# A change to a kernel

A Trainium2 kernel in raw Bass. Each change is traced through the code before it is run; then its result is given, and at the end why.

## The inputs

From the reference program:

~~~python
D_MODEL = 1024
BATCH = 1
SEQ = 512
DEPTH = 2
N_MIXERS = 3
HEAD_DIM = 64
DIFF_HEADS = D_MODEL // (2 * HEAD_DIM)
ATTN_QBLOCK = 128
DIL_HEADS = D_MODEL // HEAD_DIM
DIL_PATTERNS = ((128, 1), (512, 4), (2048, 16))
DIL_QBLOCK = 64
RWKV_HEADS = D_MODEL // HEAD_DIM
DECAY_LORA = 64
AAA_LORA = 64
GATE_LORA = 128
MEM_LEN = 256
XATT_HEADS = 4
D_FF = 2816
CONV_WIDTH = 3
ALPHA = (2 * DEPTH) ** 0.25
BETA = (8 * DEPTH) ** -0.25
LN_EPS = 1e-5
GN_EPS = 64e-5
NEG_INF = -1e30
N_A = len(range(0, DEPTH, N_MIXERS))
N_B = len(range(1, DEPTH, N_MIXERS))
N_C = len(range(2, DEPTH, N_MIXERS))
DEPTH_2 = 1
CHUNK = 64
GLA_HEADS = 4
GLA_DK = 64
GLA_DV = 128
GLA_GATE_RANK = 16
GLA_TAU = 16.0
ATT_HEADS = 8
ATT_DH = 64
IDX_HEADS = 8
IDX_DH = 32
TOPK_MAX = 256
Q_BLOCK = CHUNK
REL_BUCKETS = 32
REL_MAX_DIST = 128
N_GROUPS = 4
EXPERTS_PER_GROUP = 8
N_EXPERTS = N_GROUPS * EXPERTS_PER_GROUP
EXPERT_TOPK = 2
D_EXPERT = 128
EPS = 1e-6
GLA_QK_W = GLA_HEADS * GLA_DK
def setup_inputs(seed=0):
    out = dict(first_inputs(seed))
    for name, value in second_inputs(seed + 1).items():
        if name != "x":
            out[name + "_2"] = value
    return out
def setup_inputs(seed=0):
    import zlib
    import numpy as np
    out = dict(_drawn_inputs(seed))
    spreads = {}
    factors = {'diff_lambda': 5.7,
     'diff_subln': 3.174,
     'ffn_conv_b': 3.189,
     'g_gla_2': 10.674,
     'g_q_2': 8.0,
     'g_k_2': 8.0,
     'b_rg_2': 26.809,
     'b_re_2': 17.576,
     'rel_bias_2': 4.168,
     'g_ffn_2': 2.86}
    for name, (base, spread) in spreads.items():
        noise = np.random.default_rng([zlib.crc32(name.encode()), seed]).standard_normal(out[name].shape)
        drawn = base * np.exp(spread * noise) if base else spread * noise
        out[name] = jnp.asarray(drawn.astype(out[name].dtype))
    for name, factor in factors.items():
        out[name] = (out[name] * factor).astype(out[name].dtype)
    return out
~~~

## The kernel

This version passes the check below. Parts that the changes do not touch are left out, as marked.

~~~python
import math
from contextlib import ExitStack
import numpy as np
import concourse.bass as bass
from concourse import mybir
F32 = mybir.dt.float32
F32R = mybir.dt.float32r
I32 = mybir.dt.int32
ALU = mybir.AluOpType
ACT = mybir.ActivationFunctionType
AX_X = mybir.AxisListType.X
P = 128
T = 512
TT = T // P
# ... lines 15 to 19 left out
UC = 256
# ... lines 21 to 35 left out
DIFF_SLOPES = [2.0 ** -(h + 1) for h in range(DIFF_H)]
SLOPES = [2.0 ** (-8.0 * (h + 1) / DIL_H) for h in range(DIL_H)]
# ... lines 38 to 42 left out
class Lin:
    def __init__(self, base, step=0, reg=None):
        self.base, self.step, self.reg = base, step, reg
    def __add__(self, k):
        return Lin(self.base + k, self.step, self.reg)
    def __mul__(self, k):
        return Lin(self.base * k, self.step * k, self.reg)
    def half(self):
        assert self.step % 2 == 0
        return Lin(self.base // 2, self.step // 2, self.reg)
    @property
    def v(self):
        return self.base if self.reg is None or self.step == 0 else self.reg * self.step + self.base
    def at(self):
        return slice(self.base, self.base + 1) if self.reg is None or self.step == 0 else bass.ds(self.v, 1)
# ... lines 58 to 94 left out
def program(nc, a, out):
    with ExitStack() as ctx:
        base = (nc.sbuf_base + 31) // 32 * 32
        def at(name, kb, shape, dt=F32):
            return nc.alloc_sbuf_tensor_at(name, shape, dt, offset=base + int(kb * 1024))
# ... lines 100 to 102 left out
        xh = at("xh", 16, [P, KC, T], F32R)
        xl = at("xl", 32, [P, KC, T], F32R)
# ... lines 105 to 120 left out
        A0 = 146
# ... lines 122 to 145 left out
        x_k = at("x_k", A0 + 24, [P, KC, M])
        x_v = at("x_v", A0 + 32, [P, 2, D])
        x_q = at("x_q", 114, [P, KC, T])
        next_v = at("next_v", 110, [P, 2, 2, UC])
        x_pt = at("x_pt", A0 + 40, [P, 8, T])
        x_e = [at(f"x_e{n}", kb, [P, 4 * M]) for n, kb in enumerate((A0, A0 + 4, 106, 110))]
        f_c = at("f_c", A0, [P, 2, T])
        f_g = at("f_g", A0 + 4, [P, 2, T])
        f_y = at("f_y", A0 + 24, [P, 2, T])
        i_q = at("i_q", A0, [P, 2, T])
        i_k = at("i_k", A0 + 4, [P, T])
        i_mask_of = at("i_mask_of", A0 + 9, [P, TT * (TT + 1) // 2 * P])
        s_k = at("s_k", A0 + 14, [P, TT, T])
        s_q = at("s_q", A0 + 22, [P, TT, T])
        q_n4 = at("q_n4", A0 + 38, [P, 2, TT, T])
        s_v = at("s_v", A0 + 30, [P, TT, T])
        g_q = at("g_q", A0 + 38, [P, 2, T])
        g_k = at("g_k", A0 + 42, [P, TT, UC])
        g_v = at("g_v", A0 + 46, [P, TT, T])
        g_r = at("g_r", A0 + 30, [P, TT, T])
        g_a = at("g_a", 138, [P, TT, UC])
        g_d = at("g_d", 200, [P, TT, UC])
        g_dec = at("g_dec", 204, [P, 2, 8])
        walpha = at("walpha", 205, [P, UC])
        sm_t = at("sm_t", A0 + 14, [P, T])
        e_z = at("e_z", A0, [P, KC, T])
        e_tok = at("e_tok", A0 + 16, [P, TT, D])
        rt_t = at("rt_t", 110, [36, T])
        route = at("route", 112, [P, ROUTE])
        m_lg = at("m_lg", A0 + 48, [P, TT, 36])
        m_rb = at("m_rb", A0 + 48.75, [P, 36])
        m_tmp = at("m_tmp", A0 + 49, [P, TT, GROUPS, PER_GROUP])
        m_e = at("m_e", A0 + 49.5, [P, 5, TT, PER_GROUP])
        m_g = at("m_g", A0 + 50.25, [P, 16, TT])
        m_oh = at("m_oh", A0 + 50.5, [P, 3, TT, GROUPS])
        p_w = at("p_w", A0 + 50.75, [P, 192])
        p_row = at("p_row", A0 + 51.5, [P, TT], I32)
        p_group = at("p_group", A0 + 51.75, [P, 3], I32)
        e_cw = at("e_cw", A0 + 52, [P, TILES, PER_GROUP + 1])
# ... lines 185 to 213 left out
        i_r = at("i_r", 142, [P, 2, T])
        ps = ctx.enter_context(nc.psum_tensor("ps", [P, 8, T], F32))
# ... lines 216 to 243 left out
        U_QI, U_SM, U_QA, U_KA, U_VA, U_RA, U_QB, U_KB, U_VB, U_GA, U_GB, U_BR, U_OUT, U_RT = (
# ... lines 245 to 249 left out
        drained = [sem("drained0"), sem("drained1")]
# ... lines 251 to 270 left out
        sm_done, wi_tr, wi_s, i_qk, i_relu, i_acc, i_cut, i_mask, i_edge = (
            sem(n) for n in ("sm_done", "wi_tr", "wi_s", "i_qk", "i_relu", "i_acc", "i_cut",
# ... lines 273 to 286 left out
        e_hi, e_lo, e_done, e_xtr, e_xhi, e_xlo, e_silu, e_prod, e_htr, e_hhi, e_hlo = (
            sem("e_" + n) for n in ("hi", "lo", "done", "xtr", "xhi", "xlo", "silu", "prod", "htr", "hhi", "hlo"))
# ... lines 289 to 295 left out
        def dil_units(pg, j):
# ... lines 297 to 301 left out
            group = pg // 2 + 1
            if pg % 2 == 0:
                return [(Lin(U_ATT[1] + first), None, 0, group)]
            return [(Lin(U_ATT[1] + first + k), None, k + 1, group) for k in range(2)]
# ... lines 306 to 365 left out
        def emptied(eng, u):
            eng.wait_ge(drained[slot_of(u)], (u.half() * 2 + 2).v)
# ... lines 368 to 383 left out
        def _(sp):
# ... lines 385 to 454 left out
            def dil_load(u, pg, p, group):
                if group is None:
                    pair(u, lqkv, 3 * p * D + pg * P, (3 * p + 1) * D + pg * P)
                else:
                    square(u, lqkv, (3 * p + 2) * D + group * UC)
            for n, unit in enumerate(dil_first()):
                dil_load(*unit)
# ... lines 462 to 470 left out
            for pg, j in DIL_STEPS:
                for unit in dil_units(pg, j):
                    dil_load(*unit)
# ... lines 474 to 479 left out
            square(Lin(U_QA), w_in, C_QA)
# ... lines 481 to 484 left out
            square(Lin(U_KA), w_in, C_KA)
# ... lines 486 to 494 left out
            for n, (u, col) in enumerate(((U_QB, C_QB), (U_KB, C_KB), (U_VB, C_VB))):
# ... lines 496 to 525 left out
            def expert_weights(v, group):
                kind, g, half = EXPERT_UNITS[v]
                m, first = v % RAWS, group * PER_GROUP + g % PAIRS * 2
# ... lines 529 to 640 left out
        def _(act):
            def high(u, n=UC):
                s = slot_of(u)
                if u.step == 0 and u.base >= UNITS:
                    return
                act.wait_ge(raw_in[s], (u.half() * 32 + 32).v)
                if u.base >= 2:
                    act.wait_ge(chunk_done, (u * 2 + -2).v)
                act.activation(wh[:, s, 0:4, 0:n], raw[:, s, 0:4, 0:n], ACT.Copy).then_inc(hi_done, 1)
                act.activation(wh[:, s, 4:8, 0:n], raw[:, s, 4:8, 0:n], ACT.Copy).then_inc(hi_done, 1)
            def bank(j):
                return ps[:, j]
            def done(u, j):
                act.wait_ge(chunk_done, (u * 2 + (j + 1)).v)
            def copy_half(u, j, dst, func=ACT.Copy, scale=1.0):
                done(u, j)
                act.activation(dst(j), bank(j), func, scale=scale).then_inc(drained[slot_of(u)], 1)
            def copy_out(u, dst, func=ACT.Copy, scale=1.0):
                copy_half(u, 0, dst, func, scale)
                high(u + 2)
                copy_half(u, 1, dst, func, scale)
# ... lines 662 to 664 left out
            for c in range(KC):
                act.wait_ge(rows_landed[c // 2], 16)
                act.activation(xh[:, c], X[:, c], ACT.Copy).then_inc(xh_ready, 1)
                if c == 1:
                    high(Lin(0))
            high(Lin(1))
# ... lines 671 to 673 left out
            act.activation(subln8, par[:, 0, R_SUBLN:R_SUBLN + 1], ACT.Copy, scale=1 - LAMBDA_INIT)
# ... lines 675 to 680 left out
            def diff_store(u, role, j):
                g = u.base // 3
                copy_half(u, j, lambda j: (d_q, d_k)[role][:, g % 2, j],
                          scale=1.0 if role else 1 / DIFF_SLOPES[2 * g + j])
            def diff_exp(n):
# ... lines 686 to 689 left out
                for c in range(2):
                    act.activation((d_e, d_e1)[c][:, n % 3], d_t[:, b, c], ACT.Exp, bias=negm[:, b, c:c + 1],
                                   scale=0.125 * DIFF_SLOPES[h], accum_out=sums[:, b, c:c + 1]).then_inc(d_exp, 1)
# ... lines 693 to 699 left out
            def diff_head(h, stage):
# ... lines 701 to 708 left out
                elif stage == 1:
# ... lines 710 to 712 left out
                    act.activation(ps[:, 3], mean[:], ACT.Exp, scale=-0.5).then_inc(d_ln, 1)
                else:
                    act.wait_ge(d_on, h + 1)
                    act.activation(ps[:, 3], t2[:, 0], ACT.Copy, scale=subln8).then_inc(d_z, 1)
                    act.wait_ge(d_z, h + 1)
                    act.activation(ah[:, h], ps[:, 3], ACT.Copy).then_inc(ah_ready, 1)
            def diff_step(n):
                if n < DIFF_ITEMS:
                    diff_exp(n)
                    for u, role, q in diff_units(n):
                        if q == 1 and role < 2:
                            diff_store(u, role, 0)
                        if q == 3:
                            done(u, 1)
                            high(u + 2)
# ... lines 728 to 735 left out
            for u in range(3):
                if u < 2:
                    diff_store(Lin(u), u, 0)
                done(Lin(u), 1)
                high(Lin(u + 2))
# ... lines 741 to 747 left out
            def dil_project(u, pg, p, group):
                if group is None:
                    copy_half(u, 0, lambda j: l_q[:, pg % 2, p], scale=inv_slope[:, pg:pg + 1])
                    done(u, 1)
                    high(u + 2)
                    copy_half(u, 1, lambda j: l_k[:, pg % 2, p])
                else:
                    done(u, 1)
                    high(u + 2)
            def dil_exp(n, hd):
                m = n % 2
                act.wait_ge(l_negm, 2 * n + hd + 1)
                act.activation(l_e(n, hd), l_e(n, hd), ACT.Exp, bias=negm[:, hd, m:m + 1],
                               scale=0.125 * SLOPES[2 * (n // TT) + hd], accum_out=sums[:, hd, m:m + 1]
# ... lines 762 to 770 left out
            def dil_step(n, units):
# ... lines 772 to 785 left out
                for k, (u, pg, p, group) in enumerate(units):
                    if k == 0 and group is None:
                        copy_half(u, 0, lambda j: l_q[:, pg % 2, p], scale=inv_slope[:, pg:pg + 1])
                    if k == 0 and n >= 2:
                        dil_copy(n - 2, 2)
                    done(u, 1)
                    high(u + 2)
                    if group is None:
                        copy_half(u, 1, lambda j: l_k[:, pg % 2, p])
                if not units:
                    dil_copy(n - 2, 2)
            def next_values_high(half):
                def after(k):
                    u = Lin(U_NEXT_MV[2 * half + k])
                    done(u, 1)
                    high(u + 2)
                return after
            def norm(n, g_row, b_row=None, keep=False, memory=None, values=None):
# ... lines 804 to 818 left out
                act.activation(ps[:, RSTD], rstd[:], ACT.Exp, scale=-0.5).then_inc(ln_act, 1)
                for c in range(KC):
# ... lines 821 to 828 left out
                    if b_row is None:
                        act.activation(z, t2[:, c % 2], ACT.Copy, scale=par[:, 0, g_row + c:g_row + c + 1]
                                       ).then_inc(z_ready, 1)
                    else:
                        act.activation(by_class, as_u_j(t2[:, c % 2]), ACT.Identity,
                                       scale=par[:, 0, g_row + c:g_row + c + 1],
# ... lines 835 to 840 left out
                    else:
                        act.activation(xh[:, c], z, ACT.Copy).then_inc(xh_ready, 1)
# ... lines 843 to 847 left out
            def square_one(u, k, n, j):
                c = k * 2 + j
                act.wait_ge(drained[slot_of(u)], (u.half() * 2 + (j + 1)).v)
                act.wait_ge(acc_q_done, (c + KC * min(n, 6)).v)
                act.activation(t2[:, j:j + 1], X[:, c.at(), :], ACT.Square).then_inc(sq_done, 1)
            def residual(u0, n, early=None):
                def body(u, k):
                    square_one(u, k, n, 0)
                    done(u, 1)
                    high(u + 2)
# ... lines 858 to 863 left out
                done(Lin(u0 + 3), 1)
                high(Lin(u0 + 5))
            def skip(u, k):
                done(u, 1)
                high(u + 2)
# ... lines 869 to 873 left out
            def after_attention(layer):
                n0 = n = 3 * layer
                u0 = U_WO[layer]
                for k in range(2):
                    square_one(Lin(u0 + k), Lin(k), n, 0)
                    done(Lin(u0 + k), 1)
                    high(Lin(u0 + k + 2))
# ... lines 881 to 883 left out
                done(Lin(u0 + 2), 1)
                high(Lin(u0 + 4))
                square_one(Lin(u0 + 2), Lin(2), n, 1)
                squares(Lin(u0 + 3), Lin(3), n)
                done(Lin(u0 + 3), 1)
                high(Lin(u0 + 5))
                u0 = U_MEM[layer]
                def memory_unit(k):
                    u = Lin(u0 + k)
                    done(u, 0)
                    act.activation(x_k[:, 2 * k], bank(0)[:, 0:M], ACT.Copy).then_inc(drained[slot_of(u)], 1)
                    done(u, 1)
                    high(u + 2)
                    act.activation(x_k[:, 2 * k + 1], bank(1)[:, 0:M], ACT.Copy).then_inc(drained[slot_of(u)], 1)
                norm(n, R_LNG + 8 * n, R_LNB + 8 * n, memory=memory_unit)
                def queries(u, k):
                    for j in range(2):
                        done(u, j)
                        if j == 1:
                            high(u + 2)
                        act.activation(x_q[:, (k * 2 + j).at(), :], ps[:, j:j + 1],
                                       ACT.Copy).then_inc(drained[slot_of(u)], 1)
                over(act, U_MQ[layer], 4, queries)
                def cross_exp(i):
                    act.wait_ge(x_negm, TT * layer + i + 1)
                    for h in range(4):
                        at_ = 2048 + 1024 * (i % 2) + h * M
                        act.activation(x_e[i][:, h * M:(h + 1) * M], flat[:, at_:at_ + M], ACT.Exp,
                                       bias=negm[:, i % 2, h:h + 1], scale=1 / 16,
# ... lines 913 to 918 left out
                def values_out(k):
                    if layer == 0:
                        done(Lin(U_MV + k), 1)
                        high(Lin(U_MV + k + 2))
# ... lines 923 to 938 left out
                for part, width in enumerate(HIDDEN_PARTS):
                    def hidden(u, k):
# ... lines 941 to 943 left out
                        done(u, 0)
                        act.activation(f_c[:, b], bank(0), ACT.Identity, scale=w1, bias=bias).then_inc(f_cd, 1)
                        act.wait_ge(drained[s], (u.half() * 2 + 1).v)
                        act.activation(f_g[:, b], f_c[:, b], ACT.Gelu).then_inc(f_gd, 1)
                        done(u, 1)
                        high(u + 2)
                        act.wait_ge(drained[s], (u.half() * 2 + 2).v)
# ... lines 951 to 963 left out
            for unit in dil_first():
                dil_project(*unit)
            for n, (pg, j) in enumerate(DIL_STEPS):
                dil_step(n, dil_units(pg, j))
            for n in range(len(DIL_STEPS) - 2, len(DIL_STEPS)):
                for turn in range(3):
                    dil_copy(n, turn)
            dil_high(KC - 1)
            after_attention(1)
            norm(6, R_GMIX)
            def unit(u, dst, func=ACT.Copy, scale=1.0):
                copy_out(Lin(u), dst, func, scale)
            def pairs_of(x):
                return lambda j: x[:, 2 * j:2 * j + 2, :].rearrange("p t n -> p (t n)")
            unit(U_QI, lambda j: i_q[:, j])
            s = U_SM % 2
            done(Lin(U_SM), 0)
# ... lines 981 to 1000 stand in the diff
                    done(u, j)
                    if j == 1:
                        high(u + 2)
                    act.activation(g_v[:, 2 * j:2 * j + 2, k * UC:(k + 1) * UC],
                                   bank(j).rearrange("p (t n) -> p t n", t=2), ACT.Copy
                                   ).then_inc(drained[slot_of(u)], 1)
            for k in range(2):
                unit(U_RA + k, lambda j: g_r[:, 2 * k + j], ACT.Silu)
            exp_and_ln()
            for j in range(2):
                act.wait_ge(g_mm, j + 1)
                act.activation(pairs_of(g_d)(j), ps[:, 4 + j], ACT.Abs).then_inc(g_abs, 1)
            for j in range(2):
                act.wait_ge(g_abs, 1 + j)
                act.activation(pairs_of(g_d)(j), pairs_of(g_d)(j), ACT.Exp, scale=-1.0).then_inc(g_abs, 1)
            for j in range(2):
# ... lines 1017 to 1030 stand in the diff
                    act.wait_ge(g_ll, h - 1)
                act.activation(zz[:, h % 2], ps[:, 4 + h], ACT.Copy).then_inc(g_sq, 1)
                act.activation(t2[:, h % 2], ps[:, 4 + h], ACT.Square).then_inc(g_sq, 1)
            def gla_rstd(h):
                act.wait_ge(g_st_mm, h + 1)
                if h >= 1:
                    act.wait_ge(g_ln, 2 * h)
                act.activation(mean[:], ps[:, 4 + h], ACT.Ln, bias=eps_rms).then_inc(g_ln, 1)
                act.wait_ge(g_ln, 2 * h + 1)
                if h >= 1:
                    act.wait_ge(g_n, h)
                act.activation(rstd[:], mean[:], ACT.Exp, scale=-0.5).then_inc(g_ln, 1)
            def gla_high(h):
                act.wait_ge(g_y, h + 1)
                act.activation(gh[:, h], zz[:, h % 2], ACT.Copy).then_inc(g_hh, 1)
            gla_squares(0)
            gla_squares(1)
            act.wait_ge(g_o, TT)
# ... lines 1049 to 1057 stand in the diff
            def shared_values(k, j):
                u = Lin(U_VB + k)
                done(u, j)
# ... lines 1061 to 1077 stand in the diff
                shared_values(1, j)
            act.wait_ge(q_mm, 8)
            for n in (1, 0):
                act.activation(q_n4[:, n], ps[:, 4 - 4 * n:8 - 4 * n], ACT.Ln, bias=eps_rms).then_inc(q_ln, 1)
            for n in range(2):
                act.wait_ge(q_ln, 2 - n)
                act.activation(q_n4[:, n], q_n4[:, n], ACT.Exp, scale=-0.5).then_inc(q_ln, 1)
            def shared_exp(n, hd):
                w, m = P * (n % TT + 1), n % 2
                act.wait_ge(s_negm, 2 * n + hd + 1)
                act.activation(s_e(n, hd)[:, 0:w], s_e(n, hd)[:, 0:w], ACT.Exp, bias=negm[:, hd, m:m + 1], scale=0.125,
                               accum_out=sums[:, hd, m:m + 1]).then_inc(s_exp, 1)
            def shared_copy(n, hd):
                w = P * (n % TT + 1)
                act.wait_ge(s_tr, 2 * n + hd + 1)
                if n >= 1:
                    act.wait_ge(s_pv, n)
                act.activation(s_pt[:, hd, 0:w], ps[:, 6 + hd, 0:w], ACT.Copy).then_inc(s_ptr, 1)
            def gate_raw(u, k, j):
                done(u, j)
                if j == 1:
                    high(u + 2)
# ... lines 1100 to 1102 left out
                act.activation(dst, bank(j), ACT.Copy).then_inc(drained[slot_of(u)], 1)
            def gate(u, k, halves=range(2)):
                for j in halves:
                    done(u, j)
                    if j == 1:
                        high(u + 2, P if u.base + 2 >= U_BR else UC)
                    act.activation(gate_b[:, 2 * k + j], bank(j), ACT.Sigmoid).then_inc(drained[slot_of(u)], 1)
# ... lines 1110 to 1125 left out
            def gate_late(k):
                for j in range(2):
                    act.wait_ge(drained[(U_GA + k) % 2], (U_GA + k) // 2 * 2 + j + 1)
# ... lines 1129 to 1135 left out
            def branch(u, k, n=P):
                done(u, 1)
                high(u + 2, n)
                act.wait_ge(b_sum, (k + 1).v)
                act.activation(xh[:, k.at(), :], zz[:, k.base % 2:k.base % 2 + 1, :], ACT.Copy).then_inc(xh_ready, 1)
# ... lines 1141 to 1153 left out
            done(Lin(U_RT), 0)
# ... lines 1155 to 1200 left out
        def _(dve):
            def bank(j):
                return ps[:, j]
            def done(u, j):
                dve.wait_ge(chunk_done, (u * 2 + (j + 1)).v)
# ... lines 1206 to 1210 left out
            for c in range(KC):
                dve.wait_ge(xh_ready, c + 1)
                dve.tensor_tensor(xl[:, c], X[:, c], xh[:, c].bitcast(F32), ALU.subtract).then_inc(xl_ready, 1)
# ... lines 1214 to 1224 left out
            def diff_values(u, j):
                done(u, j)
                dve.tensor_copy(d_v[:, u.base // 3 % 2, 2 * j:2 * j + 2, :], bank(j).rearrange("p (t n) -> p t n", t=2)
                                ).then_inc(drained[slot_of(u)], 1)
# ... lines 1229 to 1275 left out
            def dil_values(u, p, group):
                for j in range(2):
                    done(u, j)
                    dve.tensor_copy(l_v[:, group % 2, p, 2 * j:2 * j + 2, :], bank(j).rearrange("p (t n) -> p t n", t=2)
                                    ).then_inc(drained[slot_of(u)], 1)
# ... lines 1281 to 1304 left out
            def dil_step(n, units):
# ... lines 1306 to 1312 left out
                for u, pg, p, group in units:
                    if group is not None:
                        dil_values(u, p, group)
# ... lines 1316 to 1319 left out
            def scale_input(c, r):
                x_hi, x_lo, out = xh[:, c.at(), :].bitcast(F32), xl[:, c.at(), :].bitcast(F32), X[:, c.at(), :]
# ... lines 1322 to 1327 left out
            def update(u, k, r=None, n=None):
# ... lines 1329 to 1332 left out
                for j in range(2):
# ... lines 1334 to 1337 left out
                    done(u, j)
                    if r == 3:
                        dve.tensor_tensor(by_class(xc), by_class(xc), classes(psum), ALU.add).then_inc(drained[s], 1)
                    else:
                        dve.tensor_tensor(xc, xc, psum, ALU.add).then_inc(drained[s], 1)
                    if n is not None and c.base < KC - 1:
                        last = c.base == KC - 2
                        if n < 6:
                            own(drained[s], u.half() * 2 + (j + 1))
# ... lines 1347 to 1356 left out
            def next_values_copy(half):
                def after(k):
# ... lines 1359 to 1361 left out
                    for j in range(2):
                        done(u, j)
                        dve.tensor_copy(next_v[:, j, k, :], bank(j)[:, 0:UC]).then_inc(drained[slot_of(u)], 1)
                return after
            def norm(n, rms=False, keep=False, values=None):
# ... lines 1367 to 1379 left out
                for c in range(KC + 1):
# ... lines 1381 to 1391 left out
                    if e >= 0 and not keep:
                        dve.wait_ge(xh_ready, KC * event + e + 1)
                        dve.tensor_tensor(xl[:, e], e_z[:, e] if n == 7 else ps[:, 2 + e % 2], xh[:, e].bitcast(F32),
                                          ALU.subtract).then_inc(xl_ready, 1)
            def after_attention(layer):
# ... lines 1397 to 1409 left out
                def cross_values(k):
# ... lines 1411 to 1413 left out
                    for j in range(2):
                        done(u, j)
                        dve.tensor_copy(x_v[:, j, k * UC:(k + 1) * UC], bank(j)[:, 0:UC]
                                        ).then_inc(drained[slot_of(u)], 1)
# ... lines 1418 to 1455 left out
                for part, width in enumerate(HIDDEN_PARTS):
                    def hidden(u, k):
# ... lines 1458 to 1462 left out
                        dve.scalar_tensor_tensor(out=f_c[:, b, 1:T], in0=bank(0)[:, 0:T - 1], scalar=w0,
                                                 in1=f_c[:, b, 1:T], op0=ALU.mult, op1=ALU.add).then_inc(f_left, 1)
                        own(f_left, F + 1)
                        dve.scalar_tensor_tensor(out=f_c[:, b, 0:T - 1], in0=bank(0)[:, 1:T], scalar=w2,
                                                 in1=f_c[:, b, 0:T - 1], op0=ALU.mult, op1=ALU.add
                                                 ).then_inc(drained[s], 1)
                        done(u, 1)
                        dve.wait_ge(f_gd, (F + 1).v)
                        dve.tensor_tensor(f_y[:, b], f_g[:, b], bank(1), ALU.mult).then_inc(drained[s], 1)
# ... lines 1472 to 1482 left out
            for u, pg, p, group in dil_first():
                if group is not None:
                    dil_values(u, p, group)
# ... lines 1486 to 1497 left out
            for m in range(8 * (TT - 1)):
                i, h = m // 8 + 1, m % 8
                w = P * (i + 1)
                dve.wait_ge(i_relu, m + 1)
                if h == 0:
                    dve.tensor_scalar(i_m(i, 0, w), i_r[:, m % 2, 0:w], wi_row[:, i, h:h + 1], None, ALU.mult
                                      ).then_inc(i_acc, 1)
                else:
                    own(i_acc, m)
                    dve.scalar_tensor_tensor(out=i_m(i, 0, w), in0=i_r[:, m % 2, 0:w], scalar=wi_row[:, i, h:h + 1],
                                             in1=i_m(i, 0, w), op0=ALU.mult, op1=ALU.add).then_inc(i_acc, 1)
                if h == 7:
                    own(i_acc, m + 1)
# ... lines 1511 to 1531 left out
            for j in range(2):
                dve.wait_ge(g_ex, j + 1)
                half = slice(2 * j, 2 * j + 2)
                dve.tensor_tensor(g_d[:, half, :], g_d[:, half, :], g_k[:, half, :], ALU.mult).then_inc(g_kd, 1)
# ... lines 1536 to 1547 left out
            def gla_scale(h):
# ... lines 1549 to 1552 left out
                dve.scalar_tensor_tensor(out=z, in0=z, scalar=par[:, 0, R_GGLA:R_GGLA + 1], in1=g_r[:, h],
# ... lines 1554 to 1562 left out
            for n in range(8):
                if n % 4 == 0:
                    dve.wait_ge(q_ln, 3 + n // 4)
                x, row = ((s_q, R_GQ), (s_k, R_GK))[n // 4]
# ... lines 1567 to 1596 left out
            def branch(u, k):
# ... lines 1598 to 1600 left out
                for j in range(2):
                    done(u, j)
                    dve.tensor_tensor(t2[:, j:j + 1], (gate_a, gate_b)[j][:, k.at(), :],
                                      ps[:, j:j + 1], ALU.mult).then_inc(drained[s], 1)
                own(drained[s], u.half() * 2 + 2)
                dve.tensor_tensor(zz[:, b], t2[:, 0], t2[:, 1], ALU.add).then_inc(b_sum, 1)
                dve.wait_ge(xh_ready, (k + (KC * MIXED + 1)).v)
                dve.tensor_tensor(xl[:, k.at(), :], zz[:, b:b + 1], xh[:, k.at(), :].bitcast(F32), ALU.subtract
# ... lines 1609 to 1621 left out
            done(Lin(U_RT), 1)
            dve.tensor_tensor(m_lg[:], bank(1)[:, 0:TT * 36].rearrange("p (t n) -> p t n", t=TT),
                              m_rb[:].unsqueeze(1).to_broadcast([P, TT, 36]), ALU.add).then_inc(drained[U_RT % 2], 1)
            own(drained[U_RT % 2], U_RT + 1)
            dve.sem_inc(drained[U_RT % 2], 1)
# ... lines 1627 to 1733 left out
            def sorted_low(tile, half):
                dve.wait_ge(e_xhi, 2 * tile + half + 1)
                c = slice(4 * half, 4 * half + 4)
# ... lines 1737 to 1751 left out
            def hidden_low(g):
                two = slice(g % PAIRS * 2, g % PAIRS * 2 + 2)
# ... lines 1754 to 1783 left out
        def _(pe):
            def begin(u):
                pe.wait_ge(lo_done, (u + 1).v)
                return slot_of(u)
            def free(u, j):
                if u.base >= 1:
                    before = u + -1
                    pe.wait_ge(drained[slot_of(before)], (before.half() * 2 + (j + 1)).v)
# ... lines 1792 to 1797 left out
            def columns(u, hi, lo, kcs=KC, width=T, ready=None, count=2):
                s = begin(u)
                def product(j, kc):
                    cols = slice(j * P, (j + 1) * P)
                    if kc == 0:
                        free(u, j)
                    mm = triple(ps[:, j, 0:width], wh[:, s, kc, cols], wl[:, s, kc, cols],
                                hi[:, kc], lo[:, kc], kc == 0, kc == kcs - 1)
                    if kc == kcs - 1:
                        mm.then_inc(chunk_done, 1)
                if ready:
                    for kc in range(kcs):
                        ready(kc)
                        for j in range(count):
                            product(j, kc)
                else:
                    for j in range(count):
                        for kc in range(kcs):
                            product(j, kc)
            def rows(u, hi, lo, tiles=TT, bank=0):
                s = begin(u)
                for t in range(tiles):
                    rows_of(u, s, t, hi, lo, TT // tiles, bank)
            def rows_of(u, s, t, hi, lo, halves=1, bank=0):
                j, side = (t // 2, t % 2) if halves == 1 else (t, 0)
                last = side == 2 - halves
                if side == 0 and bank == 0:
                    free(u, j)
                for kc in range(KC):
                    mm = triple(ps[:, bank + j, side * UC:(side + 1) * UC],
                                hi[:, kc, t * P:(t + 1) * P], lo[:, kc, t * P:(t + 1) * P], wh[:, s, kc], wl[:, s, kc],
                                kc == 0, kc == KC - 1)
                if last:
                    mm.then_inc(chunk_done, 1)
            def quarter(u, group, q):
                s = slot_of(u)
                if q == 0:
                    begin(u)
                if group is not None:
                    rows_of(u, s, q, xh, xl)
                    return
                j = q // 2
                cols = slice(j * P, (j + 1) * P)
                if q % 2 == 0:
                    free(u, j)
                for kc in range(4 * (q % 2), 4 * (q % 2) + 4):
                    mm = triple(ps[:, j], wh[:, s, kc, cols], wl[:, s, kc, cols], xh[:, kc], xl[:, kc],
                                kc == 0, kc == KC - 1)
                if q % 2:
                    mm.then_inc(chunk_done, 1)
            def split_ready(event):
                return lambda kc: pe.wait_ge(xl_ready, KC * event + kc + 1)
            def diff_scores(n):
# ... lines 1851 to 1856 left out
                for c in range(2):
                    half = slice(64 * c, 64 * c + 64)
# ... lines 1859 to 1883 left out
            def diff_step(n):
                if n < DIFF_ITEMS:
                    diff_scores(n)
                    for u, role, q in diff_units(n):
                        quarter(u, 0 if role == 2 else None, q)
# ... lines 1889 to 1893 left out
            def differential(ready):
                columns(Lin(0), xh, xl, ready=ready)
                columns(Lin(1), xh, xl)
                rows(Lin(2), xh, xl)
# ... lines 1898 to 1904 left out
            def dil_scores(n):
                j, par_ = n % TT, n // TT % 2
                cols = slice(j * P, (j + 1) * P)
                if n >= 1:
                    pe.wait_ge(l_scored, 4 * n)
                for hd in range(2):
                    part = slice(64 * hd, 64 * hd + 64)
                    pe.matmul(ps[:, 4 + hd], l_q[part, par_, 0, cols], l_k[part, par_, 0, :], start=True, stop=True)
                for p in (1, 2):
                    for hd in range(2):
                        part = slice(64 * hd, 64 * hd + 64)
# ... lines 1916 to 1933 left out
            def dil_mix(n):
                pg, j = n // TT, n % TT
                group = pg // 2 % 2
# ... lines 1937 to 1939 left out
                for k in range(6):
                    for hd in range(2):
                        cols = slice(64 * (2 * (pg % 2) + hd), 64 * (2 * (pg % 2) + hd) + 64)
                        value = l_v[:, group, 0, k, cols] if k < TT else l_v[:, group, k - 3, j, cols]
# ... lines 1944 to 1948 left out
            def dil_step(n, units):
                dil_scores(n)
                for q in range(TT):
                    if units:
                        u, _, _, group = units[0]
                        quarter(u, group, q)
                    if n >= 2 and q < 3:
                        dil_flip(n - 2, q)
                for u, _, _, group in units[1:]:
                    for q in range(TT):
                        quarter(u, group, q)
                if n >= 2:
                    dil_mix(n - 2)
            def dilated(ready):
                for unit, (u, _, _, group) in enumerate(dil_first()):
                    if group is None:
                        columns(u, xh, xl, ready=ready if unit == 0 else None)
                    else:
                        rows(u, xh, xl)
# ... lines 1968 to 1975 left out
            def stats(n):
# ... lines 1977 to 1981 left out
                pe.wait_ge(drained[last % 2], last // 2 * 2 + 2)
# ... lines 1983 to 1985 left out
            def next_value_rows(half):
                for k in range(2):
                    rows(Lin(U_NEXT_MV[2 * half + k]), mh, ml, tiles=2)
            def after_attention(layer):
# ... lines 1990 to 1992 left out
                columns(Lin(u0), ah, al, ready=lambda kc: pe.wait_ge(got, kc + 1))
                columns(Lin(u0 + 1), ah, al)
                columns(Lin(u0 + 2), ah, al)
                columns(Lin(u0 + 3), ah, al)
                pe.wait_ge(ml_done, 4 * (layer + 1))
                stats(n0)
                for k in range(4):
                    columns(Lin(U_MEM[layer] + k), mh, ml, width=M)
                first = split_ready(n0 + 1)
                over(pe, U_MQ[layer], 4, lambda u, k: columns(u, xh, xl, ready=first if k.base == 0 else None))
# ... lines 2003 to 2018 left out
                def values(k):
                    if layer == 0:
                        rows(Lin(U_MV + k), mh, ml, tiles=2)
# ... lines 2022 to 2049 left out
                over(pe, U_MO[layer], 4, lambda u, k: columns(
# ... lines 2051 to 2055 left out
                for part, width in enumerate(HIDDEN_PARTS):
                    first = split_ready(n0 + 2) if part == 0 else None
                    over(pe, u0, width, lambda u, k: columns(u, xh, xl, ready=first if k.base == 0 else None))
                    over(pe, u0 + width, 4, lambda u, k: columns(
# ... lines 2060 to 2068 left out
            after_attention(1)
            def square_stats():
                pe.wait_ge(acc_q_done, KC * 6 + KC)
                pe.matmul(ps[:, SQUARE], mean_d, acc_q[:], start=True, stop=False)
                pe.wait_ge(sq_done, KC * 7 + KC)
                pe.matmul(ps[:, SQUARE], mean_d, t2[:, 1], start=False, stop=True).then_inc(stat_mm, 1)
            for c in range(KC):
                pe.wait_ge(sq_done, KC * 6 + c + 1)
                pe.matmul(ps[:, 5], mean_d, zz[:, c % 2], start=c == 0, stop=c == KC - 1
                          ).then_inc(keep_mm, 1)
            columns(Lin(U_QI), xh, xl, ready=split_ready(6))
            columns(Lin(U_SM), xh, xl, count=1)
            pe.wait_ge(sm_done, 1)
            free(Lin(U_SM), 1)
            pe.matmul(ps[:, 1], rep32[0:32, :], sm_t[0:32, :], start=True, stop=True
                      ).then_inc(chunk_done, 1)
# ... lines 2085 to 2100 stand in the diff
                columns(Lin(U_RA + k), xh, xl)
            pe.wait_ge(i_relu, 8 * (TT - 1))
            pe.wait_ge(wa_in, 48)
            for t in range(TT):
                mm = pe.matmul(ps[:, 4 + t // 2, (t % 2) * UC:(t % 2 + 1) * UC], sm_t[64:81, t * P:(t + 1) * P],
                               walpha[64:81, :], start=True, stop=True)
# ... lines 2107 to 2112 stand in the diff
                               start=True, stop=True)
                if t % 2:
                    mm.then_inc(g_mm, 1)
            for b in range(2):
                for p in range(2):
                    for ch in range(TT):
                        part = slice(64 * b, 64 * b + 64)
# ... lines 2120 to 2126 stand in the diff
                for h in (2 * p, 2 * p + 1):
                    for c in range(8):
                        part = slice(64 * (c % 2), 64 * (c % 2) + 64)
                        mm = pe.matmul(ps[64 * (h % 2):64 * (h % 2) + 64, 4 + 2 * p + c % 2, c // 2 * P:(c // 2 + 1) * P],
# ... lines 2131 to 2137 stand in the diff
                for c in range(8):
                    mm = pe.matmul(ps[:, 4 + h, 64 * c:64 * (c + 1)], g_st[part, h // 2, c, :],
                                   g_q[part, h // 2, 64 * c:64 * (c + 1)], start=True, stop=True)
                mm.then_inc(g_o, 1)
# ... lines 2142 to 2154 stand in the diff
                if n == 4:
                    emptied(pe, Lin(U_VB))
                    emptied(pe, Lin(U_VB + 1))
                pe.matmul(ps[:, (n + 4) % 8], half_mean, q_n4[:, n // 4, n % 4], start=True, stop=True
                          ).then_inc(q_mm, 1)
            def shared_scores(n):
                p, i = n // TT, n % TT
                if i == 0:
                    pe.wait_ge(q_n, 5 + p)
                if n >= 1:
                    pe.wait_ge(s_scored, 2 * n)
                for hd in range(2):
                    part = slice(64 * hd, 64 * hd + 64)
                    pe.matmul(ps[:, 4 + hd, 0:P * (i + 1)], s_q[part, p, i * P:(i + 1) * P], s_k[part, p, 0:P * (i + 1)],
                              start=True, stop=True).then_inc(s_qk, 1)
            def shared_flip(n, hd):
# ... lines 2171 to 2189 left out
            columns(Lin(U_GA), xh, xl)
            for n in range(SHARED_STEPS + 2):
# ... lines 2192 to 2196 left out
                if n < SHARED_STEPS:
                    quarter(Lin(U_GA + 1 + n // 4), None, n % 4)
                else:
                    for q in range(2):
                        quarter(Lin(U_GB + 1), None, 2 * (n - SHARED_STEPS) + q)
                if n >= 2:
                    shared_mix(n - 2)
            for k in range(2, 4):
                columns(Lin(U_GB + k), xh, xl)
            pe.wait_ge(s_ll, TT)
            pe.wait_ge(g_ll, TT)
            def branch(u, k):
                s = begin(u)
# ... lines 2210 to 2218 left out
            over(pe, U_OUT, 4, lambda u, k: columns(u, xh, xl, ready=first if k.base == 0 else None))
            square_stats()
            columns(Lin(U_RT), xh, xl, ready=split_ready(8), count=1)
# ... lines 2222 to 2281 left out
            def down(v, g):
# ... lines 2283 to 2287 left out
                for part in range(2):
                    for e in range(2):
                        cols = slice(e * D + part * T, e * D + (part + 1) * T)
# ... lines 2291 to 2327 left out
def by_chunk(rows):
    return np.ascontiguousarray(rows.reshape(rows.shape[0], KC, P).transpose(2, 1, 0))
def parameters(inputs):
    par = np.zeros((P, 3, P), np.float32)
    for row, name in ((R_LNG, "ln_g"), (R_LNB, "ln_b"), (R_GMIX, "g_mix_2"), (R_GFFN, "g_ffn_2"),
                      (R_SUBLN, "diff_subln"), (R_GGLA, "g_gla_2")):
        rows = inputs[name].reshape(-1, P)
        par[:, 0, row:row + rows.shape[0]] = rows.T
# ... lines 2336 to 2358 left out
~~~

## The check

Each version is built for the chip and then run in the instruction-level simulator with its race detector on. The run must end, and the outputs must be finite and agree with the reference within bounds. A version can fail by a data race, a semaphore race, a deadlock, NaN or inf, wrong values, a read of memory that it has not written, or a refusal by the build. The simulator fills memory that was never written with NaN and refuses most reads of bytes that still belong to an earlier tile.

## Change 1, to the kernel above

~~~diff
--- before.py
+++ after.py
@@ -981,20 +981,30 @@
             act.activation(sm_t[0:80, :], ps[0:80, 0, :], ACT.Copy).then_inc(sm_done, 1)
             done(Lin(U_SM), 1)
             high(Lin(U_SM + 2))
-            act.activation(i_k[:], ps[:, 1], ACT.Copy).then_inc(drained[s], 1)
-            act.sem_inc(drained[s], 1)
+            act.activation(i_k[:], ps[:, 1], ACT.Copy).then_inc(drained[s], 2)
             act.wait_ge(wi_tr, 1)
             act.activation(wi_row, ps[:, 4, 0:32].rearrange("p (t n) -> p t n", t=TT), ACT.Copy, scale=1 / 16
                            ).then_inc(wi_s, 1)
-            for m in range(8 * (TT - 1)):
-                i = m // 8 + 1
-                act.wait_ge(i_qk, m + 1)
-                if m >= 2:
-                    act.wait_ge(i_acc, m - 1)
-                act.activation(i_r[:, m % 2, 0:P * (i + 1)], ps[:, 4 + m % 4, 0:P * (i + 1)], ACT.Relu
-                               ).then_inc(i_relu, 1)
-            unit(U_QA, lambda j: g_q[:, j], scale=1 / 8)
-            unit(U_KA, pairs_of(g_k))
+            def index_relus(group):
+                for m in range(4 * group, 4 * group + 4):
+                    i = m // 8 + 1
+                    act.wait_ge(i_qk, m + 1)
+                    if m >= 2:
+                        act.wait_ge(i_acc, m - 1)
+                    act.activation(i_r[:, m % 2, 0:P * (i + 1)], ps[:, 4 + m % 4, 0:P * (i + 1)], ACT.Relu
+                                   ).then_inc(i_relu, 1)
+            index_relus(0)
+            index_relus(1)
+            copy_half(Lin(U_QA), 0, lambda j: g_q[:, j], scale=1 / 8)
+            index_relus(2)
+            high(Lin(U_QA + 2))
+            copy_half(Lin(U_QA), 1, lambda j: g_q[:, j], scale=1 / 8)
+            index_relus(3)
+            index_relus(4)
+            copy_half(Lin(U_KA), 0, pairs_of(g_k))
+            index_relus(5)
+            high(Lin(U_KA + 2))
+            copy_half(Lin(U_KA), 1, pairs_of(g_k))
             for k in range(2):
                 u = Lin(U_VA + k)
                 for j in range(2):
@@ -1017,14 +1027,15 @@
                 act.wait_ge(g_abs, 3 + j)
                 act.activation(pairs_of(g_d)(j), pairs_of(g_d)(j), ACT.Ln, bias=ones[:, 0:1]).then_inc(g_abs, 1)
             unit(U_QB, lambda j: s_q[:, j])
+            unit(U_QB + 1, lambda j: s_q[:, 2 + j])
             for j in range(2):
                 act.wait_ge(g_mm, j + 3)
                 act.activation(pairs_of(g_d)(j), ps[:, 6 + j], ACT.Exp).then_inc(g_ex, 1)
             act.wait_ge(g_mm, 5)
             for j in range(2):
                 act.activation(g_dec[:, j], ps[:, 4 + j, 0:8], ACT.Exp, scale=1 / 16).then_inc(g_ex, 1)
-            unit(U_QB + 1, lambda j: s_q[:, 2 + j])
             unit(U_KB, lambda j: s_k[:, j])
+            unit(U_KB + 1, lambda j: s_k[:, 2 + j])
             def gla_squares(h):
                 act.wait_ge(g_o, h + 1)
                 if h >= 2:
@@ -1049,9 +1060,6 @@
             for s in range(2):
                 act.wait_ge(drained[s], (U_QB + s) // 2 * 2 + 2)
             act.activation(q_n4[:, 0], s_q[:], ACT.Square).then_inc(q_sq, 1)
-            unit(U_KB + 1, lambda j: s_k[:, 2 + j])
-            gla_rstd(0)
-            gla_rstd(1)
             for s in range(2):
                 act.wait_ge(drained[s], (U_KB + s) // 2 * 2 + 2)
             act.activation(q_n4[:, 1], s_k[:], ACT.Square).then_inc(q_sq, 1)
@@ -1061,17 +1069,19 @@
                 act.activation(s_v[:, 2 * j:2 * j + 2, k * UC:(k + 1) * UC],
                                bank(2 * k + j).rearrange("p (t n) -> p t n", t=2), ACT.Copy
                                ).then_inc(drained[slot_of(u)], 1)
+            gla_rstd(0)
+            gla_rstd(1)
+            done(Lin(U_VB), 1)
+            high(Lin(U_VB + 2))
             for h in range(2):
                 gla_high(h)
                 gla_squares(h + 2)
-            done(Lin(U_VB), 1)
-            high(Lin(U_VB + 2))
+            for j in range(2):
+                shared_values(0, j)
             gla_rstd(2)
             gla_rstd(3)
             gla_high(2)
             gla_high(3)
-            for j in range(2):
-                shared_values(0, j)
             done(Lin(U_VB + 1), 1)
             high(Lin(U_VB + 3))
             for j in range(2):
@@ -2085,16 +2095,24 @@
             for t in range(TT):
                 tr = pe.transpose(ps[:, 4, t * 8:(t + 1) * 8], sm_t[32:40, t * P:(t + 1) * P], ident[32:40, 32:40])
             tr.then_inc(wi_tr, 1)
+            def index_scores(group):
+                for m in range(4 * group, 4 * group + 4):
+                    i, h = m // 8 + 1, m % 8
+                    rows_ = slice(32 * (h % 4), 32 * (h % 4) + 32)
+                    if m >= 4:
+                        pe.wait_ge(i_relu, m - 3)
+                    pe.matmul(ps[:, 4 + m % 4, 0:P * (i + 1)], i_q[rows_, h // 4, i * P:(i + 1) * P],
+                              i_k[rows_, 0:P * (i + 1)], start=True, stop=True).then_inc(i_qk, 1)
+            quarter(Lin(U_QA), None, 0)
             pe.wait_ge(wi_s, 1)
-            for m in range(8 * (TT - 1)):
-                i, h = m // 8 + 1, m % 8
-                rows_ = slice(32 * (h % 4), 32 * (h % 4) + 32)
-                if m >= 4:
-                    pe.wait_ge(i_relu, m - 3)
-                pe.matmul(ps[:, 4 + m % 4, 0:P * (i + 1)], i_q[rows_, h // 4, i * P:(i + 1) * P],
-                          i_k[rows_, 0:P * (i + 1)], start=True, stop=True).then_inc(i_qk, 1)
-            columns(Lin(U_QA), xh, xl)
-            rows(Lin(U_KA), xh, xl)
+            index_scores(0)
+            for q in range(1, TT):
+                quarter(Lin(U_QA), None, q)
+                index_scores(q)
+            for q in range(TT):
+                quarter(Lin(U_KA), 0, q)
+                if q < 2:
+                    index_scores(4 + q)
             for k in range(2):
                 rows(Lin(U_VA + k), xh, xl)
             for k in range(2):
@@ -2107,6 +2125,7 @@
                 if t % 2:
                     mm.then_inc(g_mm, 1)
             columns(Lin(U_QB), xh, xl)
+            columns(Lin(U_QB + 1), xh, xl)
             for t in range(TT):
                 pe.wait_ge(g_la, t // 2 + 1)
                 mm = pe.matmul(ps[:, 6 + t // 2, (t % 2) * UC:(t % 2 + 1) * UC], later, g_a[:, t, :],
@@ -2120,7 +2139,7 @@
                         mm = pe.matmul(ps[:, 4 + b, p * 4 + ch:p * 4 + ch + 1], g_a[part, ch, p * P:(p + 1) * P],
                                        ones[part, 0:1], start=True, stop=True)
             mm.then_inc(g_mm, 1)
-            columns(Lin(U_QB + 1), xh, xl)
+            columns(Lin(U_KB), xh, xl)
             pe.wait_ge(g_kd, 2)
             pe.wait_ge(g_ex, 4)
             for p in range(2):
@@ -2131,7 +2150,7 @@
                                        g_d[part, c // 2, 64 * h:64 * h + 64], g_v[part, c // 2, P * h:P * (h + 1)],
                                        start=True, stop=True)
                 mm.then_inc(g_mm, 1)
-            columns(Lin(U_KB), xh, xl)
+            columns(Lin(U_KB + 1), xh, xl)
             pe.wait_ge(g_state, 16)
             for h in range(TT):
                 part = slice(64 * (h % 2), 64 * (h % 2) + 64)
@@ -2142,13 +2161,15 @@
             def gla_stats(h):
                 pe.wait_ge(g_sq, 2 * h + 2)
                 pe.matmul(ps[:, 4 + h], mean_p, t2[:, h % 2], start=True, stop=True).then_inc(g_st_mm, 1)
-            columns(Lin(U_KB + 1), xh, xl)
+            rows(Lin(U_VB), xh, xl)
             gla_stats(0)
             gla_stats(1)
-            rows(Lin(U_VB), xh, xl)
-            gla_stats(2)
-            gla_stats(3)
-            rows(Lin(U_VB + 1), xh, xl, bank=2)
+            s = begin(Lin(U_VB + 1))
+            for t in range(TT):
+                if t == 3:
+                    gla_stats(2)
+                    gla_stats(3)
+                rows_of(Lin(U_VB + 1), s, t, xh, xl, bank=2)
             pe.wait_ge(q_sq, 2)
             pe.wait_ge(g_ln, 2 * TT)
             for n in range(8):
~~~

### Trace

1. Hunks in order, without judgement.
- ACT, U_SM: `then_inc(drained[s], 2)` replaces an increment of 1 plus `act.sem_inc`.
- ACT: 24 Relus become six groups of four, with the halves of U_QA (`g_q`) and U_KA (`g_k`) between them; `i_qk`, `i_acc`, `i_relu`, `drained`.
- ACT: U_QB+1 and U_KB+1 move earlier (`s_q[:,2:4]`, `s_k[:,2:4]`).
- ACT: `gla_rstd(0/1)` goes after the `q_n4[:,1]` Square; `high(U_VB+2)` goes ahead of `gla_high(0)`; `shared_values(0, j)` goes ahead of `gla_rstd(2)`, writing `s_v`.
- PE: U_QA and U_KA in quarters between `index_scores` groups (banks 0, 1 against 4 to 7).
- PE: U_QB+1, U_KB, U_KB+1 and U_VB each come one place earlier; `gla_stats(2/3)` goes before tile 3 of U_VB+1 (banks 2, 3).

2. The increment of 2. Does a reader of `drained[s]` break? `free(Lin(U_QA), 0)` waits for the U_SM base plus 1, and j=1 for plus 2. Both now come when the i_k copy completes. Bank 0 was read by the `sm_t` copy, earlier on ACT, so the +1 arrives later than it could have but never early. The total per unit is still 2. The Trainium skill's overview says compute semaphores step by 1; whether the builder refuses a 2 is not shown by any printed line. A residual doubt for H.

3. Index section on PE. Order: QA q0, wait `wi_s`, idx0, q1, idx1, q2, idx2, q3, idx3, KA q0, idx4, q1, idx5, q2, q3.
ACT: relu0, relu1, QA half 0, relu2, high(QA+2), QA half 1, relu3, relu4, KA half 0, relu5, high(KA+2), KA half 1.

Is there a cycle? `quarter(QA,0)` needs U_SM drained, which ACT posts before its `wi_tr` wait; the transposes precede the quarter on PE. Scores m=4 wait `i_relu >= 1` and m=7 wait 4, so each group needs only the Relus of the group before. Middle: idx2, m=8..11, needs `i_relu` 5..8, which relu0 and relu1 supply. QA half 0 needs the chunk of q1, before idx1. `high(U_QA+2)` needs q3; PE reaches q3 after idx2, whose waits are met. KA half 0 needs KA q1 (tile 1 closes bank 0), after idx4, which needs `i_relu` up to 16: relu3, issued before. Last: m=23 needs 20, supplied by relu4. KA q2's `free` for half 1 needs QA half 1, already on ACT ahead of relu3. No cycle in the printed order.

`begin(QA)` needs `lo_done`, whose producer is left out, so its placement relative to DVE's index loop cannot be checked.

4. Addresses here. `g_q` is A0+38..42 and `g_k` A0+42..46. `i_q` is A0..4, `i_k` A0+4..6, `i_mask_of` A0+9..14, and `i_r` 142..146. None of these overlap. Where `i_m` lives is left out. Banks 0 and 1 hold the quarters, banks 4 to 7 the scores, so no bank is shared.

5. QA by quarters: is the accumulation the same? q=0 covers kc 0..3 with start at kc 0, q=1 covers kc 4..7 with the stop and `chunk_done`. The scores between go to other banks, so no `first_mm` in them can clear bank 0's bits; the skill's PSUM page confines the clear to the output's own bank. KA by quarters with group 0 calls `rows_of`, as `rows` did.

6. QB+1 and KB+1 earlier. PE runs QB, QB+1, the `later` matmuls, the part that raises `g_mm` to 5, KB, then waits `g_kd` 2 and `g_ex` 4. ACT runs unit QB, unit QB+1, then `g_mm` 3..5 and the `g_ex` steps, then KB, KB+1. The `g_ex` increments depend on `g_mm` up to 5, all before KB on PE. KB+1 on PE needs KB drained, which ACT does without a further GLA wait. `sm_t` (A0+14..16) shares bytes with `s_k[:,0]`, but ACT still waits `g_mm` 5, issued after the last `sm_t` matmul. Holds on the printed lines.

7. VB and the stats. `gla_stats(0)` now follows `rows(VB)`, which needs KB+1 drained: done on ACT before `gla_squares(0)`. The `q_sq` Squares come next, then `gla_rstd(0)`. `gla_stats(2)` before t=3 needs `g_sq >= 6` from `gla_squares(2)`, which needs `g_y >= 1` but nothing of U_VB+1. So there is no deadlock. Stats use banks 6 and 7; U_VB+1 uses 2 and 3.

8. `shared_values(0, j)` moved. It formerly came after `gla_high(2)` and `gla_high(3)`, whose `act.wait_ge(g_y, h + 1)` required `g_y >= 4`. Now the last such wait before it is `gla_high(1)`, `g_y >= 2`. What lies under its destination?
`s_v = at("s_v", A0 + 30, [P, TT, T])` and `g_r = at("g_r", A0 + 30, [P, TT, T])`: identical bytes, 8 KiB, tile t of one over head t of the other.
- j=0 writes `s_v[:, 0:2, 0:256]`, the first 1 KiB of `g_r[:,0]` and `g_r[:,1]`. Heads 0 and 1 are finished by `g_y >= 2`. Safe.
- j=1 writes `s_v[:, 2:4, 0:256]`, the first 1 KiB of `g_r[:,2]` and `g_r[:,3]`. `gla_scale(2)` on DVE reads `in1=g_r[:, h]` and has not been waited for.

9. Could DVE read heads 2 and 3 earlier? `gla_scale` works in place on `z` and reads `g_r[:, h]` as the gate. ACT writes `rstd` for head 2 in `gla_rstd(2)`, now after `shared_values(0, 1)`; a `g_n` handshake protects that `rstd`. If the omitted lines 1549 to 1552 hold the matching `g_ln` wait and the multiply by `rstd`, head 2's gate read comes after the overwrite on every schedule: ordered, but the data is U_VB's. If the gate read does not wait on `g_ln`, it is unordered with the ACT write, a race. The in-place chain and the names `g_ln`, `g_n` favour the first reading. Both orders break what `g_y >= 4` formerly protected.

10. Effect: for heads 2 and 3, tokens 0..255 are gated by raw values of the B branch in place of Silu outputs. The bytes are finite and written, so neither NaN nor an unwritten read arises. That is half the tokens of half the heads, a large error.

11. Weighing: the `s_v` over `g_r` overwrite is the certain fault, most likely seen as wrong numbers since `gla_rstd(2)` follows the write on ACT and head 2's scaling needs it. A race report comes next, if the hidden wait is weaker than supposed; a refusal of the increment of 2 is a lesser possibility. The forecast is a run that ends with finite but wrong outputs.

Verdict before the run: it gives wrong values (chance of passing: 4 in 100).

### Result

The version read memory that it had not written, or went out of bounds.

~~~text
RuntimeError: Attempt to read data for sbuf tensor g_r_113 (id: 70) accessed memory that's potentially conflicting with
  - s_v_109 (line 99, 
~~~

## Trying a fix

Step 8 found this: the refused read is of g_r_113, in conflict with s_v_109, both placed at A0 + 30. "line 99" belongs to s_v_109; the message is cut there. shared_values(0, 1) needs g_y >= 4, so it goes after gla_high(3); shared_values(0, 0) stays early.

~~~diff
--- before.py
+++ after.py
@@ -1077,10 +1077,10 @@
                 gla_high(h)
                 gla_squares(h + 2)
-            for j in range(2):
-                shared_values(0, j)
+            shared_values(0, 0)
             gla_rstd(2)
             gla_rstd(3)
             gla_high(2)
             gla_high(3)
+            shared_values(0, 1)
             done(Lin(U_VB + 1), 1)
             high(Lin(U_VB + 3))
~~~

The write of s_v[:, 2:4] now follows g_y >= 4, after heads 2 and 3 have read g_r. The early half touches only tiles 0 and 1, released by g_y >= 2. Counts on drained are unchanged, and U_VB+1 uses banks 2 and 3, so no wait cycle appears. The main risk is a memory check that works by whole tensor instead of bytes; a left-out line may also hide a second fault. Chance of passing: 77 in 100.

The patched version passed the check.

The pass confirms that the check accepts `shared_values(0, 0)` ahead of the last two `g_r` reads, so the risk of a test by whole tensor did not come true. The patch cures the fault; the patched version was not run on a chip. It gives up the early place of `shared_values(0, 1)` alone. That `g_y` counts finished `g_r` reads is likely but not shown, since its increment is in left-out lines; the order that the patch restores rests on it.

## Why change 1 failed

Two names whose address ranges overlap share bytes, so on each shared byte the last read of the old value must come before the first write under the new name. The rule follows from the sharing itself; the message shows that the simulator refuses a read under the old name of bytes that now conflict with the new one. Before the change, the waits inside `gla_high(2)` and `gla_high(3)` stood ahead of both halves. Which head tripped the check is likely 2, but the message does not say. A chip would gate the first 256 tokens of heads 2 and 3 with U_VB values wherever the gate read comes after the write.

The trace in hindsight. Steps 8 and 9 found the cause. The false step is 10: "The bytes are finite and written, so neither NaN nor an unwritten read arises", carried into step 11's "a run that ends with finite but wrong outputs". It took a read under the old name, of bytes since written under another name, to be let through. `g_r` and `s_v` are two tensors from two `at` calls, so ownership by name applies, and the forecast should have been a refused read.

Step 3's numbers hold: m=23 waits `i_relu >= 20`, which relu groups 0 to 4 supply. Step 2's doubt about `then_inc(drained[s], 2)` is settled for the build: that line stands in the patched version, which passed. What a chip does with a step of 2 is not run.

To carry over. When a write is moved ahead of a wait, look for other tensors whose ranges overlap the bytes written, and check that their last reads of those bytes are still ordered before the write. In the simulator most late reads under the old name are refused as a conflict before any wrong value shows.
